# A change to a kernel

A Trainium2 kernel in raw Bass. Each change is traced through the code before it is run; then its result is given, and at the end why.

## The inputs

From the reference program:

~~~python
D_MODEL = 2048
BATCH = 1
SEQ = 256
DEPTH = 1
RMS_EPS = 1e-6
ROPE_THETA = 10000.0
MIX_WIDTH = D_MODEL
HG_WIDTH = MIX_WIDTH // 2
HG_DK = 128
HG_DV = 128
HG_HEADS = HG_WIDTH // HG_DV
HG_CHUNK = 64
NSA_WIDTH = MIX_WIDTH - HG_WIDTH
NSA_DH = 64
NSA_HEADS = NSA_WIDTH // NSA_DH
NSA_KV = 2
NSA_REP = NSA_HEADS // NSA_KV
CMP_LEN = 32
CMP_STRIDE = 16
CMP_HIDDEN = 256
SEL_LEN = 64
SEL_TOP = 16
WINDOW = 512
Q_BLOCK = 128
MEM_LEN = 256
X_HEADS = 4
X_DH = 128
D_FF = ((8 * D_MODEL // 3) + 255) // 256 * 256
IN_SIZES = (HG_HEADS * HG_DK, HG_HEADS * HG_DK, HG_WIDTH, HG_WIDTH,
            NSA_WIDTH,
            NSA_KV * NSA_DH, NSA_KV * NSA_DH,
            NSA_KV * NSA_DH, NSA_KV * NSA_DH,
            NSA_KV * NSA_DH, NSA_KV * NSA_DH,
            NSA_HEADS * 3)
D_IN = sum(IN_SIZES)
kernel_name = "hybrid_hgrn2_nsa_macaron_layer"
~~~

The reference program's inputs, by name, type and shape:

~~~text
x: float32 [1, 256, 2048]
mem: float32 [1, 256, 2048]
positions: int32 [1, 256]
ffn1_norm: float32 [1, 2048]
ffn1_w_gate: float32 [1, 2048, 5632]
ffn1_w_up: float32 [1, 2048, 5632]
ffn1_w_down: float32 [1, 5632, 2048]
mix_norm: float32 [1, 2048]
w_in: float32 [1, 2048, 5936]
hgrn_lb_logits: float32 [2, 1024]
hgrn_out_norm: float32 [1, 1024]
nsa_cmp_pe: float32 [1, 32, 64]
nsa_cmp_k_w1: float32 [1, 2048, 256]
nsa_cmp_k_w2: float32 [1, 256, 64]
nsa_cmp_v_w1: float32 [1, 2048, 256]
nsa_cmp_v_w2: float32 [1, 256, 64]
w_out: float32 [1, 2048, 2048]
xattn_norm: float32 [1, 2048]
mem_norm: float32 [1, 2048]
xattn_wq: float32 [1, 2048, 512]
xattn_wk: float32 [1, 2048, 512]
xattn_wv: float32 [1, 2048, 512]
xattn_wo: float32 [1, 512, 2048]
ffn2_norm: float32 [1, 2048]
ffn2_w_gate: float32 [1, 2048, 5632]
ffn2_w_up: float32 [1, 2048, 5632]
ffn2_w_down: float32 [1, 5632, 2048]
final_norm: float32 [2048]
~~~

## The kernel

This version passes the check below. Parts that the changes do not touch are left out, as marked.

~~~python
from contextlib import ExitStack
import concourse.bass as bass
from concourse import mybir
P = 128
F32 = mybir.dt.float32
F32R = mybir.dt.float32r
I32 = mybir.dt.int32
U8 = mybir.dt.uint8
ALU = mybir.AluOpType
ACT = mybir.ActivationFunctionType
AX_X = mybir.AxisListType.X
D = 2048
SEQ = 256
NT = SEQ // P
MEM = 256
EPS = 1e-6
D_FF = 5632
HG_HEADS, HG_D = 8, 128
HG_W = HG_HEADS * HG_D
NSA_HEADS, NSA_KV, DH = 16, 2, 64
REP = NSA_HEADS // NSA_KV
CMP_LEN, CMP_STRIDE, CMP_HIDDEN = 32, 16, 256
N_CMP = (SEQ - CMP_LEN) // CMP_STRIDE + 1
CPAD = 16
X_HEADS, X_DH = 4, 128
D_IN = 4 * HG_W + NSA_HEADS * DH + 6 * NSA_KV * DH + NSA_HEADS * 3
C_NSA = 4 * HG_W
C_KV = NSA_HEADS * DH
C_GATE = C_KV + 6 * NSA_KV * DH
W_NSA = C_GATE + NSA_HEADS * 3
W_Z = (W_NSA + 63) // 64 * 64
NEG = -1e30
TWO_PI = 6.283185307179586
PI_A = 6.28125
PI_B = 0.00193500518798828125
PI_C = TWO_PI - PI_A - PI_B
ROUND = 12582912.0
NW = 512
KT_U = 2
SLOTS = 4
KD = D // P
KF = D_FF // P
U_G = KD // KT_U
U_D = KF // KT_U
FF_CHUNKS = D_FF // NW
D_CHUNKS = D // NW
IN_GROUPS = ([(C_NSA + C_KV, NW), (C_NSA + C_KV + NW, D_IN - C_NSA - C_KV - NW),
# ... lines 48 to 51 left out
U_IN = U_DN1 + U_D * D_CHUNKS
CMP = -1
MID = ([(g, j) for g in range(5) for j in range(U_G)] + [(5, j) for j in range(6)]
       + [(CMP, j) for j in range(U_G)] + [(5, j) for j in range(6, U_G)]
       + [(g, j) for g in range(6, len(IN_GROUPS)) for j in range(U_G)])
OUT_ORDER = ([(n, j) for n in (0, 1) for j in (4, 5)] + [(n, j) for n in (0, 1) for j in (6, 7)]
             + [(n, j) for n in (2, 3) for j in (4, 5, 6, 7)])
OUT_NSA = len(OUT_ORDER)
OUT_COLS = (2, 3, 0, 1)
OUT_ORDER += [(n, j) for n in OUT_COLS for j in range(4)]
U_CMP = U_IN + MID.index((CMP, 0))
U_OUT = U_IN + len(MID)
FILL_ROPE, FILL_ROPED, FILL_Q, FILL_K, FILL_CMP = 1, 2, 2, 2, U_G
FILL_HID, FILL_KV, FILL_SC, FILL_PC = 2, 2, 2, 4
_LEFT = (len(MID) - 4 * U_G - 8 * FILL_ROPE - FILL_ROPED - FILL_Q - FILL_K - FILL_CMP - FILL_HID - FILL_KV - FILL_SC
         - FILL_PC)
SLOTS_U, SLOTS_ALL = 35, 36
ITEM_UNITS = [_LEFT * (i + 1) // SLOTS_U - _LEFT * i // SLOTS_U for i in range(SLOTS_U)]
HG_STEPS = 3 + 2 * 7
HG_FILL = (0, 1, 2, 4, 6, 8, 10, 12, 14, 16)
assert U_IN + 4 * U_G + 8 * FILL_ROPE + FILL_ROPED + FILL_Q + FILL_K == U_CMP
U_MEMK = U_OUT + U_G * D_CHUNKS
U_XQ = U_MEMK + U_G
U_MEMV = U_XQ + U_G
U_XO = U_MEMV + U_G
U_XOG = X_HEADS // KT_U
MEMT_AT = (7, 9, 15)
X_AT, X_SQ = (6, 8, 9, 10), (5, 7, 9, 11)
WARM = 16
FIRST = 2
U_GU2 = U_XO + U_XOG * D_CHUNKS
GATE2 = -2
XO_GATE = ((0, 0), (0, 1), (1, 0), (1, 1), (2, 0), (2, 1), (GATE2, 0), (GATE2, 1), (3, 0), (3, 1))
assert len(XO_GATE) == U_XOG * D_CHUNKS + 2
U_DN2 = U_GU2 + 2 * U_G * FF_CHUNKS
U_END = U_DN2 + U_D * D_CHUNKS
B_H1 = 0
B_MIXN = B_H1 + FF_CHUNKS
B_MIX = B_MIXN + 4
B_XAN = B_MIX + 2
B_KX = B_XAN + 4
B_F2N = B_KX + 1
B_H2 = B_F2N + 4
V_F1, V_MIX, V_XA, V_MEM, V_F2, V_LB, V_PE, V_HG = 0, 16, 32, 48, 64, 80, 96, 112
V_ROWS = 120
C_ACT = 768
N_F1, N_MEM, N_MIX, N_XA, N_F2, N_FIN = range(6)
LEVELS = [1, 2, 4, 8, 16, 32, 64]
CB = 32
N_IN = 5
def layer_program(nc, a, c, out):
    with ExitStack() as ctx:
        def sem(name):
            return ctx.enter_context(nc.semaphore(name))
        arena = ctx.enter_context(nc.sbuf_tensor("arena", [P, 206 * 1024], U8))
        base = (nc.sbuf_base - 206 * 1024 + 63) // 64 * 64
        at = [base]
        def put(name, shape, dt, size=4):
            n = size
            for s in shape[1:]:
                n *= s
            t = nc.alloc_sbuf_tensor_at(name, shape, dt, offset=at[0])
            at[0] += (n + 31) // 32 * 32
            return t
        x = put("x", [P, NT, D], F32)
        at_xT = [at[0]]
        xT_hi = put("xT_hi", [P, KD, SEQ], F32R)
        xT_lo = put("xT_lo", [P, KD, SEQ], F32R)
        xt_end = at[0]
        w_raw_at = at[0]
        w_raw = put("w_raw", [P, SLOTS, KT_U, NW], F32)
        w_hi = put("w_hi", [P, SLOTS, KT_U, NW], F32R)
        w_lo = put("w_lo", [P, SLOTS, KT_U, NW], F32R)
        ang_at = at[0]
        sg = put("silu_gate", [P, NT, NW], F32)
        hb = put("ff_hidden", [P, NT, NW], F32)
        keep = at[0]
        kxT = put("kxT", [P, X_HEADS, MEM], F32)
# ... lines 130 to 132 left out
        memt_raw = [nc.alloc_sbuf_tensor_at(f"memt_raw{i}", [P, 4, MEM], F32, offset=keep + 4096 * i) for i in range(2)]
        ident = put("ident", [P, P], F32)
        causal = put("causal", [P, SEQ], F32)
        cmp_add = put("cmp_add", [P, NT, N_CMP], F32)
        cmp_mul = put("cmp_mul", [P, NT, N_CMP], F32)
        diag_blk = put("diag_blk", [P, REP], F32)
        inv_f = put("inv_f", [P, DH // 2], F32)
        pos_i = put("pos_i", [P, NT], I32)
        pos_f = put("pos_f", [P, NT], F32)
        vec = put("vec", [P, V_ROWS], F32)
        sin_t = put("sin_t", [P, NT, DH // 2], F32)
        cos_t = put("cos_t", [P, NT, DH // 2], F32)
        ang = nc.alloc_sbuf_tensor_at("ang", [P, 4, NT, DH // 2], F32, offset=ang_at)
        ss = put("ss", [P, 6, NT, 4], F32)
        var = put("var", [P, 6, NT], F32)
        std = put("std", [P, 6, NT], F32)
        rstd = put("rstd", [P, 6, NT], F32)
        lb_w = put("lb_w", [P, 5, HG_HEADS], F32)
        w2 = put("w2", [P, 2, 2, DH], F32)
        at[0] = (at[0] - w_raw_at + 511) // 512 * 512 + w_raw_at
        ff = at[0]
        ffT_hi = put("ffT_hi", [P, KF, SEQ], F32R)
        ffT_lo = put("ffT_lo", [P, KF, SEQ], F32R)
        ff_end = at[0]
        assert ff_end <= base + 206 * 1024, ff_end - base
        def place(name, shape, off, dt=F32):
            n = 1 if dt == U8 else 4
            for s in shape[1:]:
                n *= s
            assert ff + off + n <= ff_end, name
            return nc.alloc_sbuf_tensor_at(name, shape, dt, offset=ff + off)
        xt_raw = place("xt_raw", [P, KD, SEQ], 0)
        warm_up = place("warm_up", [P, P], 16384)
        z_qf = place("z_qf", [P, NT, 2 * HG_W], 0)
        z_ig = place("z_ig", [P, NT, 2 * HG_W], 16384)
        z_n = place("z_n", [P, NT, W_Z], 32768)
        o1 = 32768 + 4 * NT * W_Z
# ... lines 170 to 195 left out
        def place_xt(name, shape):
            n = 4
            for d in shape[1:]:
                n *= d
            t_ = nc.alloc_sbuf_tensor_at(name, shape, F32, offset=xt[0])
            xt[0] += n
            assert xt[0] <= xt_end, name
            return t_
# ... lines 204 to 210 left out
        att = place("att", [P, HG_HEADS, NT, P], 0)
        att_x = place("att_x", [P, HG_HEADS, P], 8192)
        att_c = place("att_c", [P, HG_HEADS, NT, CB], 12288)
        lvl_f32 = place("lvl_f32", [P, N_IN * CB // 2 + CB], 86016)
        lvl_mask = place("lvl_mask", [P, N_IN, CB // 2], 88064, U8)
        ident_c = lvl_f32[:, N_IN * CB // 2:]
        qx = place("qx", [P, NT, X_HEADS * X_DH], 16384)
        qxT = place("qxT", [P, X_HEADS, SEQ], 20480)
        mix_hi = place("mix_hi", [P, KD // 2, SEQ], 0, F32R)
        mix_lo = place("mix_lo", [P, KD // 2, SEQ], 8192, F32R)
        px = place("px", [P, X_HEADS, NT, MEM], 0)
        pxT = place("pxT", [P, X_HEADS, MEM // P, SEQ], 8192)
        xst = place("xst", [P, 3, X_HEADS, NT], 45056)
        OX = 40
        MEM_T = 28
        psum = ctx.enter_context(nc.psum_tensor("psum", [P, 8, 512], F32))
        pair = [psum[:, 0:2, :], psum[:, 2:4, :]]
        turn = [psum[:, 4:6, :].rearrange("p b (k t) -> p (b k) t", t=SEQ),
                psum[:, 6:8, :].rearrange("p b (k t) -> p (b k) t", t=SEQ)]
        gate2 = psum[:, 6:8, :]
        hturn = [psum[:, 4 + 2 * b:6 + 2 * b, :].rearrange("p b (k t) -> p (b k) t", t=SEQ) for b in range(2)]
        w_loaded = [sem(f"w_loaded{i}") for i in range(SLOTS)]
        w_hi_ready = sem("w_hi_ready")
        w_lo_ready = sem("w_lo_ready")
        unit_done = sem("unit_done")
# ... lines 236 to 352 left out
        block = ctx.enter_context(nc.Block())
        def cols(w, j, c0, width):
            return w[KT_U * P * j:KT_U * P * (j + 1), c0:c0 + width].rearrange("(k p) n -> p k n", p=P)
        def dyn_cols(w, j, chunk):
            return w[KT_U * P * j:KT_U * P * (j + 1), bass.ts(chunk, NW)].rearrange("(k p) n -> p k n", p=P)
        @block.sync
        def _(sp):
            def load(u, slot, src, first=False):
                if not first:
                    sp.wait_ge(w_lo_ready, u - (SLOTS - 1))
                sp.dma_start(w_raw[:, slot, :, 0:src.shape[2]], src).then_inc(w_loaded[slot], 16)
            def load_mem(i):
                sp.dma_start(mem_x[i % 2][:], a["mem"][:, i * NW:(i + 1) * NW].rearrange("(t p) n -> p t n", p=P))\
                  .then_inc(mem_loaded[i % 2], 16)
            def load_memt(i):
                sp.dma_start(memt_raw[i % 2][:], a["memt"][4 * P * i:4 * P * (i + 1), :].rearrange("(k p) t -> p k t", p=P))\
                  .then_inc(memt_loaded[i % 2], 16)
            def load_xt(j):
                sp.dma_start(xt_raw[:, KT_U * j:KT_U * j + KT_U, :],
                             a["xt"][KT_U * P * j:KT_U * P * (j + 1), :].rearrange("(k p) t -> p k t", p=P))\
                  .then_inc(xt_loaded[j], 16)
            def gate_up(u0, wg, wu, k0):
                for k in range(k0, 2 * U_G):
                    w, j = (wg, wu)[k // U_G], k % U_G
# ... lines 377 to 396 left out
            def down(u0, w):
                for n in range(D_CHUNKS):
                    for j in range(U_D):
                        u = u0 + U_D * n + j
                        if u == U_DN1:
                            load_mem(0)
                            load_mem(1)
                        if u in (U_DN1 + 20, U_DN1 + 21):
                            sp.wait_ge(mem_sq, u - U_DN1 - 19)
                            load_mem(u - U_DN1 - 18)
                        load(u, u % SLOTS, cols(w, j, n * NW, NW))
            sp.dma_start(vec[:], a["vec"]).then_inc(vec_loaded, 16)
            gate_up(U_GU1, a["g1"], a["u1"], 0)
            down(U_DN1, a["d1"])
# ... lines 411 to 448 left out
        def _(act):
            chain = [0]
            def link(ins):
                chain[0] += 1
                ins.then_inc(act_step, 1)
                act.wait_ge(act_step, chain[0])
            def split(u, slot, turn_no, first=False):
                act.wait_ge(w_loaded[slot], 16 * turn_no)
                if not first:
                    act.wait_ge(unit_done, u - (SLOTS - 1))
                nc.scalar.activation(w_hi[:, slot], w_raw[:, slot], ACT.Copy).then_inc(w_hi_ready, 1)
            def step(u):
                if u + SLOTS < U_END:
                    split(u + SLOTS, u % SLOTS, u // SLOTS + 2)
            mid = [0]
            def fill(n):
                for _ in range(n):
                    step(U_IN + mid[0])
                    mid[0] += 1
            def take(b, pos, dst, kt, scale=None, junk=None):
                act.wait_ge(turned, b + 1)
                if scale is None:
                    nc.scalar.activation(dst[:, kt:kt + 4, :] if isinstance(kt, int) else dst[:, bass.ts(kt[0], 4), :],
                                         turn[pos], ACT.Copy).then_inc(turn_hi, 1)
                    return
                for j in range(4):
                    last = nc.scalar.activation(dst[:, kt + j, :], turn[pos][:, j, :], ACT.Copy,
                                                scale=vec[:, scale + j:scale + j + 1])
                last.then_inc(turn_hi, 1)
            def squares(src, norm, n):
                for t in range(NT):
                    last = nc.scalar.activation(sg[:, t, :], src[:, t, n * NW:(n + 1) * NW], ACT.Square,
                                                accum_out=ss[:, norm, t, n:n + 1])
                last.then_inc(sq_done, 1)
                sq[0] += 1
                act.wait_ge(sq_done, sq[0])
            sq = [0]
            def root(norm):
                act.wait_ge(var_ready, norm + 1)
                nc.scalar.activation(std[:, norm, :], var[:, norm, :], ACT.Sqrt).then_inc(std_ready, 1)
            def load_table(i):
                if i == 0:
                    act.dma_start(pos_i[:], a["pos"].rearrange("(t p) -> p t", p=P), allow_slow_non_contiguous=True)\
                       .then_inc(const_loaded, 16)
                elif i < 6:
                    dst, name = ((inv_f, "inv_f"), (causal, "causal"), (cmp_add, "cmp_add"), (cmp_mul, "cmp_mul"),
                                 (diag_blk, "diag_blk"))[i - 1]
                    act.dma_start(dst[:], c[name]).then_inc(const_loaded, 16)
                else:
                    act.dma_start(w2[:, i - 6], a[("kw2", "vw2")[i - 6]].rearrange("(k p) n -> p k n", p=P))\
                       .then_inc(const_loaded, 16)
            def split_cols(dst, kt, src, k0, scale, done, count=4):
                for j in range(count):
                    last = nc.scalar.activation(dst[:, kt + j, :], src[:, k0 + j, :], ACT.Copy,
                                                scale=vec[:, scale + j:scale + j + 1])
                last.then_inc(done, 1)
            def split_x(j):
                act.wait_ge(xt_loaded[j], 16)
                split_cols(xT_hi, KT_U * j, xt_raw, KT_U * j, V_F1 + KT_U * j, xs_hi, KT_U)
            def split_mem(n):
                act.wait_ge(memt_loaded[n % 2], 16 * (n // 2 + 1))
                split_cols(ffT_hi, MEM_T + 4 * n, memt_raw[n % 2], 0, V_MEM + 4 * n, memt_hi)
            def mem_squares(n):
                act.wait_ge(mem_loaded[n % 2], 16 * (n // 2 + 1))
                for t in range(NT):
                    last = nc.scalar.activation(sg[:, t, :], mem_x[n % 2][:, t, :], ACT.Square,
                                                accum_out=ss[:, N_MEM, t, n:n + 1])
                last.then_inc(mem_sq, 1)
                act.wait_ge(mem_sq, n + 1)
            act.wait_ge(warm, 1)
            nc.scalar.activation(std[:, N_F1, :], std[:, N_F1, :], ACT.Copy)
            act.wait_ge(vec_loaded, 16)
            for j in range(FIRST):
                for k in range(KT_U):
# ... lines 523 to 527 left out
                    nc.scalar.activation(xT_hi[:, kt, :], xt_raw[:, kt, :], ACT.Copy,
                                         scale=vec[:, V_F1 + kt:V_F1 + kt + 1]).then_inc(xs_hi if last else first_hi, 1)
                    if j == 0:
                        act.wait_ge(w_loaded[0] if k else w_first, 16)
# ... lines 532 to 581 left out
            def ffn_down(u0, norm, b_h, b_x, s_x, xr):
                for n in range(D_CHUNKS):
# ... lines 584 to 604 left out
                    if b_x is None and n == D_CHUNKS - 1:
                        nc.scalar.activation(std[:, norm, :], rstd[:, N_F2, :], ACT.Sqrt)
                        for t in range(NT):
# ... lines 608 to 613 left out
                            nc.scalar.activation(x[:, t, C_ACT:D - NW], x[:, t, C_ACT:D - NW], ACT.Copy,
                                                 scale=rstd[:, norm, t:t + 1]).then_inc(out_scaled, 1)
                        return
                    act.wait_ge(x_ready, xr + n + 1)
# ... lines 618 to 630 left out
            for b in range(2):
                act.wait_ge(q_turned, b + 1)
                nc.scalar.activation(qT[:, 4 * b:4 * b + 4, :], turn[b], ACT.Copy).then_inc(q_taken, 1)
            fill(FILL_Q)
            act.wait_ge(k_turned, 1)
            nc.scalar.activation(kT[:].rearrange("p b g s -> p (b g) s"), turn[0], ACT.Copy).then_inc(k_taken, 1)
            act.wait_ge(blk_ready, 1)
            nc.scalar.activation(blk_hi[:], blk[:], ACT.Copy).then_inc(blk_hi_ready, 1)
            fill(FILL_K)
            fill(FILL_CMP)
# ... lines 641 to 648 left out
            nc.scalar.activation(scT[:].rearrange("p s q -> p (s q)"), psum[:, 6:8, :].rearrange("p b n -> p (b n)"),
                                 ACT.Copy).then_inc(sc_copied, 1)
            for t in range(NT):
                act.wait_ge(sc_ready, t + 1)
                nc.scalar.activation(pc[:, t, :], pc[:, t, :], ACT.Exp, scale=DH ** -0.5).then_inc(ec_ready, 1)
            fill(FILL_PC)
            act.wait_ge(pc_turned, 1)
            nc.scalar.activation(pcT[0:REP * N_CMP], psum[0:REP * N_CMP, 6, :].rearrange("p (t g s) -> p t g s", t=NT, g=2),
                                 ACT.Copy).then_inc(pcT_ready, 1)
            def width(i):
                return P if i < 8 else 2 * P
            def exps(i):
                t, h0 = i // 8, 2 * (i % 8)
                act.wait_ge(s_taken, i + 1)
                for hh in range(2):
                    for b in range(2):
                        w = width(i)
                        r = prob[i % 3][:, hh, b * w:(b + 1) * w]
                        last = nc.scalar.activation(r, r, ACT.Exp, scale=DH ** -0.5,
                                                    bias=mx[:, t, h0 + hh, b:b + 1],
                                                    accum_out=sm[:, t, h0 + hh, b:b + 1])
                last.then_inc(e_ready, 1)
            def takeT(m):
                act.wait_ge(p_turned, m + 1)
                if m >= 2:
                    act.wait_ge(pv_done, m - 1)
                w = 2 * width(m // 2)
                nc.scalar.activation(probT[:, m % 2, 0:w], psum[:, 6, 0:w], ACT.Copy).then_inc(pT_ready, 1)
            def take_pair(i):
                act.wait_ge(p_turned, 2 * i + 2)
                if i:
                    act.wait_ge(pv_done, 2 * i)
                nc.scalar.activation(probT[:, :, 0:2 * P], psum[:, 6, :].rearrange("p (x s) -> p x s", x=2),
                                     ACT.Copy).then_inc(pT_ready, 2)
            hg_at = [0]
            def recurrence_step():
# ... lines 685 to 694 left out
                elif k == 1:
                    for b in range(2):
                        act.wait_ge(hq_turned, b + 1)
                        nc.scalar.activation(qfT[:, 4 * b:4 * b + 4, :], hturn[b], ACT.Copy).then_inc(hq_taken, 1)
                elif k == 2:
                    act.wait_ge(z_ready, len(IN_GROUPS))
# ... lines 701 to 722 left out
            def out_fill(n):
                for _ in range(n):
                    step(U_OUT + out_at[0])
                    out_at[0] += 1
            def slot(q):
                if q < SLOTS_U:
                    fill(ITEM_UNITS[q])
                else:
                    out_fill(1)
            def take_o(k):
                t, g = k // 2, k % 2
                act.wait_ge(pv_done, REP * (k + 1))
                nc.scalar.activation(nsa_hi[:, 4 * g:4 * g + 4, t * P:(t + 1) * P],
                                     psum[:, 7, :].rearrange("p (j s) -> p j s", s=P), ACT.Copy).then_inc(o_hi, 1)
            for i in range(18):
                if 2 <= i < 10:
# ... lines 739 to 758 left out
            nc.scalar.activation(att_x[:].rearrange("p h s -> p (h s)"),
                                 psum[:, 6:8, :].rearrange("p b n -> p (b n)"), ACT.Copy).then_inc(cross_taken, 1)
            out_fill(1)
            for t in range(NT):
# ... lines 763 to 794 left out
            for j in range(U_G):
                step(U_XQ + j)
                if j == 2:
                    act.wait_ge(turned, B_KX + 1)
                    nc.scalar.activation(kxT[:, 0:2, :], turn[0][:, 0:2, :], ACT.Copy).then_inc(turn_hi, 1)
            step(U_MEMV)
            step(U_MEMV + 1)
            act.wait_ge(qx_turned, 1)
            nc.scalar.activation(qxT[:], turn[0], ACT.Copy).then_inc(qx_taken, 1)
            step(U_MEMV + 2)
            for h in range(X_HEADS):
                act.wait_ge(xm_ready, h + 1)
                for t in range(NT):
                    last = nc.scalar.activation(px[:, h, t, :], psum[:, 4 + h, t * MEM:(t + 1) * MEM], ACT.Exp,
                                                scale=X_DH ** -0.5, bias=xst[:, 0, h, t:t + 1],
                                                accum_out=xst[:, 1, h, t:t + 1])
                last.then_inc(xe_ready, 1)
                if h % 2:
                    step(U_MEMV + 3 + h // 2)
            for h in range(X_HEADS):
                act.wait_ge(xp_turned, h + 1)
                nc.scalar.activation(pxT[:, h].rearrange("p k s -> p (k s)"), psum[:, 4 + h, :], ACT.Copy)\
                  .then_inc(xpT_ready, 1)
                if h % 2:
                    step(U_MEMV + 5 + h // 2)
            act.wait_ge(unit_done, U_MEMV + U_G)
            nc.scalar.activation(vx[:, 1, :], pair[0][:, 1, :], ACT.Copy, scale=rstd[:, N_MEM, 1:2]).then_inc(vx_ready, 1)
            step(U_MEMV + 7)
            for i in range(2):
                act.wait_ge(xo_done, i + 1)
                nc.scalar.activation(ffT_hi[:, OX + 2 * i:OX + 2 * i + 2, :], turn[0][:, 2 * i:2 * i + 2, :], ACT.Copy)\
                  .then_inc(xo_hi, 1)
            for i in range(4):
                step(U_XO + i)
            take(B_F2N, 0, xT_hi, 0, V_F2)
            step(U_XO + 4)
            step(U_XO + 5)
            take(B_F2N + 1, 0, xT_hi, 4, V_F2 + 4)
            step(U_XO + 6)
            act.wait_ge(x_ready, 8 + 1)
            squares(x, N_F2, 0)
            step(U_XO + 7)
            take(B_F2N + 2, 0, xT_hi, 8, V_F2 + 8)
# ... lines 838 to 844 left out
        def _(dve):
            chain = [0]
            def link(ins):
                chain[0] += 1
                ins.then_inc(dve_step, 1)
                dve.wait_ge(dve_step, chain[0])
            def split(u, slot):
                dve.wait_ge(w_hi_ready, u + 1)
                nc.vector.tensor_tensor(w_lo[:, slot], w_raw[:, slot], w_hi[:, slot].bitcast(F32), ALU.subtract)\
                  .then_inc(w_lo_ready, 1)
            def step(u):
                if u + SLOTS < U_END:
                    split(u + SLOTS, u % SLOTS)
            mid = [0]
            def fill(n):
                for _ in range(n):
# ... lines 861 to 864 left out
                    if g != CMP and j == U_G - 1:
                        c0, width = IN_GROUPS[g]
                        dst, d0 = ((z_n, c0 - C_NSA) if c0 >= C_NSA else
                                   (z_ig, c0 - 2 * HG_W) if c0 >= 2 * HG_W else (z_qf, c0))
                        dve.wait_ge(unit_done, u + 1)
                        for t in range(NT):
                            last = nc.vector.tensor_scalar(dst[:, t, d0:d0 + width], pair[g % 2][:, t, 0:width],
                                                           rstd[:, N_MIX, t:t + 1], None, ALU.mult)
                        last.then_inc(z_ready, 1)
            def take(b, pos, lo, klo, hi, khi, scale=None):
                dve.wait_ge(turn_hi, b + 1)
                if scale is None:
                    dyn = not isinstance(klo, int)
                    lo_v = lo[:, bass.ts(klo[0], 4), :] if dyn else lo[:, klo:klo + 4, :]
                    hi_v = hi[:, bass.ts(khi[0], 4), :] if dyn else hi[:, khi:khi + 4, :]
                    nc.vector.tensor_tensor(lo_v, turn[pos], hi_v.bitcast(F32), ALU.subtract).then_inc(turn_lo, 1)
                    return
                for j in range(4):
                    last = nc.vector.scalar_tensor_tensor(
                        out=lo[:, klo + j, :], in0=turn[pos][:, j, :], scalar=vec[:, scale + j:scale + j + 1],
                        in1=hi[:, khi + j, :].bitcast(F32), op0=ALU.mult, op1=ALU.subtract)
                last.then_inc(turn_lo, 1)
            def variance(norm, sq, done=None):
                dve.wait_ge(done or sq_done, sq)
                link(nc.vector.tensor_reduce(var[:, norm, :], ss[:, norm], AX_X, ALU.add))
                nc.vector.tensor_scalar(var[:, norm, :], var[:, norm, :], 1.0 / D, EPS, ALU.mult, ALU.add)\
                  .then_inc(var_ready, 1)
            def inverse(norm):
                dve.wait_ge(std_ready, norm + 1)
                nc.vector.reciprocal(rstd[:, norm, :], std[:, norm, :]).then_inc(rstd_ready, 1)
                dve.wait_ge(rstd_ready, norm + 1)
            def split_cols(lo, klo, src, k0, hi, khi, scale, done, count=4):
                for j in range(count):
                    last = nc.vector.scalar_tensor_tensor(
                        out=lo[:, klo + j, :], in0=src[:, k0 + j, :], scalar=vec[:, scale + j:scale + j + 1],
                        in1=hi[:, khi + j, :].bitcast(F32), op0=ALU.mult, op1=ALU.subtract)
                last.then_inc(done, 1)
            def split_x(j):
                dve.wait_ge(xs_hi, j + 1)
                k = KT_U * j
                split_cols(xT_lo, k, xt_raw, k, xT_hi, k, V_F1 + k, xs_lo, KT_U)
            def split_mem(n):
                dve.wait_ge(memt_hi, n + 1)
                split_cols(ffT_lo, MEM_T + 4 * n, memt_raw[n % 2], 0, ffT_hi, MEM_T + 4 * n, V_MEM + 4 * n, memt_lo)
            def lower_bound_args():
                l0, l1 = vec[:, V_LB:V_LB + 8], vec[:, V_LB + 8:V_LB + 16]
                link(nc.vector.tensor_tensor(lb_w[:, 4, :], l0, l1, ALU.max))
                nc.vector.tensor_tensor(lb_w[:, 0, :], l0, lb_w[:, 4, :], ALU.subtract)
                nc.vector.tensor_tensor(lb_w[:, 1, :], l1, lb_w[:, 4, :], ALU.subtract).then_inc(lb_exp, 1)
            def lower_bound():
                dve.wait_ge(lb_exp, 2)
                link(nc.vector.tensor_tensor(lb_w[:, 4, :], lb_w[:, 2, :], lb_w[:, 3, :], ALU.add))
                link(nc.vector.reciprocal(lb_w[:, 4, :], lb_w[:, 4, :]))
                link(nc.vector.tensor_tensor(lb_w[:, 0, :], lb_w[:, 2, :], lb_w[:, 4, :], ALU.mult))
                link(nc.vector.tensor_scalar(lb_w[:, 1, :], lb_w[:, 0, :], -1.0, 1.0, ALU.mult, ALU.add))
# ... lines 920 to 936 left out
            for j in range(FIRST):
                for k in range(KT_U):
# ... lines 939 to 946 left out
                    if last:
                        lo.then_inc(xs_lo, 1)
                        dve.wait_ge(w_hi_ready, j + 1)
                    else:
# ... lines 951 to 956 left out
            def ffn_up(u0, norm, b_h, b_x3, s_x3, base_c, sq):
# ... lines 958 to 980 left out
                with dve.Fori(1, FF_CHUNKS) as ch:
                    body(ch, False)
            def residual(src, n, factor):
                for t in range(NT):
                    xc = x[:, t, n * NW:(n + 1) * NW]
                    last = nc.vector.scalar_tensor_tensor(out=xc, in0=src[:, t, :], scalar=factor, in1=xc,
                                                          op0=ALU.mult, op1=ALU.add)
                last.then_inc(x_ready, 1)
# ... lines 989 to 1054 left out
            dve.wait_ge(blk_hi_ready, 1)
            nc.vector.tensor_tensor(blk_lo[:], blk[:], blk_hi[:].bitcast(F32), ALU.subtract).then_inc(blk_lo_ready, 1)
            fill(FILL_K)
            fill(FILL_CMP)
# ... lines 1059 to 1080 left out
            for t in range(NT):
# ... lines 1082 to 1092 left out
                link(nc.vector.tensor_reduce(cm, p3, AX_X, ALU.max))
                nc.vector.tensor_tensor(p3, p3, cm.unsqueeze(2).broadcast_to(sh), ALU.subtract).then_inc(sc_ready, 1)
            for t in range(NT):
                p3 = pc[:, t, :].rearrange("p (h n) -> p h n", n=N_CMP)
# ... lines 1097 to 1133 left out
            def take_o(k):
                t, g = k // 2, k % 2
                dve.wait_ge(o_hi, k + 1)
                nc.vector.tensor_tensor(nsa_lo[g][:, :, t * P:(t + 1) * P],
                                        psum[:, 7, :].rearrange("p (j s) -> p j s", s=P),
                                        nsa_hi[:, 4 * g:4 * g + 4, t * P:(t + 1) * P].bitcast(F32),
                                        ALU.subtract).then_inc(o_taken, 1)
            out_at = [0]
            def out_fill(n):
                for _ in range(n):
                    i = out_at[0]
                    out_at[0] += 1
                    if i < OUT_NSA and OUT_ORDER[i] in ((0, 7), (1, 7)):
                        c = OUT_ORDER[i][0]
                        dve.wait_ge(unit_done, U_OUT + i + 1)
                        for t in range(NT):
                            xc = x[:, t, c * NW:(c + 1) * NW]
                            last = nc.vector.tensor_tensor(xc, pair[c][:, t, :], xc, ALU.add)
                        last.then_inc(x_part, 1)
                    step(U_OUT + i)
            hg_at = [0]
            def recurrence_step():
# ... lines 1156 to 1208 left out
                nc.vector.copy_predicated(
                    a5[:, :, :, 1, :], m4.broadcast_to([P, 8, CB // (2 * m), m]),
                    psum[:, 4 + n % 4, 0:4 * CB].rearrange("p (c b m) -> p c b m", c=8, m=m)).then_inc(lv_taken, 1)
            def slot(q):
                if q < SLOTS_U:
                    fill(ITEM_UNITS[q])
                else:
                    out_fill(1)
# ... lines 1217 to 1276 left out
            for j in range(U_G):
                step(U_XQ + j)
                if j == 2:
                    dve.wait_ge(turn_hi, B_KX + 1)
                    nc.vector.tensor_copy(kxT[:, 2:4, :], turn[0][:, 2:4, :]).then_inc(turn_lo, 1)
            dve.wait_ge(unit_done, U_XQ + U_G)
            for t in range(NT):
# ... lines 1284 to 1287 left out
            for h in range(X_HEADS):
                dve.wait_ge(xs_done, h + 1)
                link(nc.vector.tensor_reduce(xst[:, 2, h, :], psum[:, 4 + h, :].rearrange("p (t s) -> p t s", t=NT),
                                             AX_X, ALU.max))
                nc.vector.tensor_scalar(xst[:, 0, h, :], xst[:, 2, h, :], -X_DH ** -0.5, None, ALU.mult)\
                  .then_inc(xm_ready, 1)
            for h in range(X_HEADS):
                dve.wait_ge(xe_ready, h + 1)
                link(nc.vector.reciprocal(xst[:, 2, h, :], xst[:, 1, h, :]))
                for t in range(NT):
                    last = nc.vector.tensor_scalar(px[:, h, t, :], px[:, h, t, :], xst[:, 2, h, t:t + 1], None, ALU.mult)
                last.then_inc(xp_ready, 1)
                if h % 2:
                    step(U_MEMV + 3 + h // 2)
            for j in range(5, U_G - 1):
                step(U_MEMV + j)
            dve.wait_ge(unit_done, U_MEMV + U_G)
            nc.vector.tensor_scalar(vx[:, 0, :], pair[0][:, 0, :], rstd[:, N_MEM, 0:1], None, ALU.mult).then_inc(vx_ready, 1)
            step(U_MEMV + U_G - 1)
            for i in range(2):
                dve.wait_ge(xo_hi, i + 1)
                nc.vector.tensor_tensor(ffT_lo[:, OX + 2 * i:OX + 2 * i + 2, :], turn[0][:, 2 * i:2 * i + 2, :],
                                        ffT_hi[:, OX + 2 * i:OX + 2 * i + 2, :].bitcast(F32),
                                        ALU.subtract).then_inc(xo_lo, 1)
            def residual_xo(n, u):
                dve.wait_ge(unit_done, u + 1)
                residual(pair[(n + 1) % 2], n, 1.0)
            step(U_XO)
            residual_xo(0, U_XO + 1)
            step(U_XO + 1)
            step(U_XO + 2)
            residual_xo(1, U_XO + 3)
            step(U_XO + 3)
            take(B_F2N, 0, xT_lo, 0, xT_hi, 0, V_F2)
            step(U_XO + 4)
# ... lines 1323 to 1352 left out
        def _(pool):
            for n in range(2 * len(LEVELS) - 2):
                m = LEVELS[n // 2]
                hs = slice(4 * (n % 2), 4 * (n % 2) + 4)
                t4 = tots[m][:, hs].rearrange("p h (b x) -> p (h b) x", x=2)
                if n < 2:
                    pool.wait_ge(kf_ready, n + 1)
                else:
                    pool.wait_ge(tot_ready, n - 1)
                nc.gpsimd.tensor_tensor(tots[2 * m][:, hs].rearrange("p h b -> p (h b)"),
                                        t4[:, :, 0], t4[:, :, 1], ALU.mult).then_inc(tot_ready, 1)
            pool.wait_ge(hq_turned, 2)
            pool.wait_ge(tot_ready, 2 * len(LEVELS) - 2)
            for i, (r0, r1, c0, c1) in enumerate(((CB, 2 * CB, 0, CB), (3 * CB, P, 2 * CB, 3 * CB), (2 * CB, P, 0, 2 * CB))):
                if i:
                    pool.wait_ge(att_zeroed, i)
                nc.gpsimd.memset(att[r0:r1, :, :, c0:c1].rearrange("p h t s -> p (h t) s"), 0.0).then_inc(att_zeroed, 1)
        @block.tensor
        def _(pe):
            def unit(u, slot, hi, khi, lo, klo, dst, width, first, last, by_tile=False):
                if by_tile:
                    pe.wait_ge(first_lo, u + 1)
                else:
                    pe.wait_ge(w_lo_ready, u + 1)
                for kk in range(KT_U):
                    if by_tile and kk:
                        pe.wait_ge(xs_lo, u + 1)
                        pe.wait_ge(w_lo_ready, u + 1)
                    for t in range(NT):
                        ts = slice(t * P, (t + 1) * P)
                        passes = ((hi[:, khi + kk, ts], w_hi), (hi[:, khi + kk, ts], w_lo), (lo[:, klo + kk, ts], w_hi))
                        for n, (act_t, w) in enumerate(passes):
                            mm = nc.tensor.matmul(dst[:, t, 0:width], act_t, w[:, slot, kk, 0:width],
                                                  start=(first and kk == 0 and n == 0),
                                                  stop=(last and kk == KT_U - 1 and n == 2))
                mm.then_inc(unit_done, 1)
            def half_unit(u, k0, dst, t, last):
                if t == 0:
                    pe.wait_ge(w_lo_ready, u + 1)
                ts = slice(t * P, (t + 1) * P)
                for kk in range(KT_U):
                    passes = ((ffT_hi[:, k0 + kk, ts], w_hi), (ffT_hi[:, k0 + kk, ts], w_lo), (ffT_lo[:, k0 + kk, ts], w_hi))
                    for n, (act_t, w) in enumerate(passes):
                        mm = nc.tensor.matmul(dst[:, t, :], act_t, w[:, u % SLOTS, kk, :], start=False,
                                              stop=(last and kk == KT_U - 1 and n == 2))
                if last:
                    mm.then_inc(fin_done, 1)
            def batch(b, pos, src, wait_taken=True):
                if wait_taken:
                    pe.wait_ge(turn_lo, b)
                for j in range(4):
                    for t in range(NT):
                        tr = nc.tensor.transpose(turn[pos][:, j, t * P:(t + 1) * P], src(j, t), ident[:])
                tr.then_inc(turned, 1)
            def x_tiles(n):
                return lambda j, t: x[:, t, (4 * n + j) * P:(4 * n + j + 1) * P]
# ... lines 1409 to 1568 left out
            def scores(i):
                t, h0 = i // 8, 2 * (i % 8)
                w = P if t == 0 else 2 * P
                if i:
                    pe.wait_ge(s_taken, i)
                for hh in range(2):
                    h = h0 + hh
                    r = slice((h % 2) * DH, (h % 2 + 1) * DH)
                    for b in range(2):
                        mm = nc.tensor.matmul(psum[:, 4 + hh, b * w:(b + 1) * w], qT[r, h // 2, t * P:(t + 1) * P],
                                              kT[r, b, h // REP, 0:w], start=True, stop=True)
                mm.then_inc(s_done, 1)
            def turn_p(m):
                i, hh = m // 2, m % 2
                w = P if i < 8 else 2 * P
                pe.wait_ge(p_ready, i + 1)
                if m == 0:
                    pe.wait_ge(pcT_ready, 1)
                else:
                    pe.wait_ge(pT_ready, m)
                for k in range(2 * w // P):
                    tr = nc.tensor.transpose(psum[:, 6, k * P:(k + 1) * P], prob[i % 3][:, hh, k * P:(k + 1) * P], ident[:])
                tr.then_inc(p_turned, 1)
            def turn_pair(i):
                pe.wait_ge(p_ready, i + 1)
                pe.wait_ge(pcT_ready, 1)
                if i:
                    pe.wait_ge(pT_ready, 2 * i)
                for c in range(4):
                    tr = nc.tensor.transpose(psum[:, 6, c * P:(c + 1) * P],
                                             prob[i % 3][:, c // 2, (c % 2) * P:(c % 2 + 1) * P], ident[:])
                tr.then_inc(p_turned, 2)
# ... lines 1601 to 1622 left out
            def turn_qf(b, col):
                for j in range(4):
                    for t in range(NT):
                        c0 = col + (4 * b + j) * HG_D
                        tr = nc.tensor.transpose(hturn[b][:, j, t * P:(t + 1) * P], z_qf[:, t, c0:c0 + HG_D], ident[:])
                return tr
# ... lines 1629 to 1680 left out
            def out_fill(n):
                for _ in range(n):
# ... lines 1683 to 1700 left out
                    unit(u, u % SLOTS, mix_hi, 2 * j, mix_lo, 2 * j, pair[c % 2], NW, c < 2 and j == 0, j == 3)
            def slot(q):
                if q < SLOTS_U:
                    fill(ITEM_UNITS[q])
                else:
                    out_fill(1)
# ... lines 1707 to 1737 left out
            for t in range(NT):
                if t:
                    pe.wait_ge(cross_taken, 1)
                for h in range(HG_HEADS):
# ... lines 1742 to 1744 left out
                    if t == 1:
                        mm = nc.tensor.matmul(dst, att_x[:, h, :], z_ig[:, 0, vs], start=False, stop=True)
                mm.then_inc(ho_done, 1)
            out_fill(3)
            pe.wait_ge(mix_ready, 1)
            for m in range(2):
                batch(B_MIX + m, m,
                      lambda j, t: z_ig[:, t, HG_W + (4 * m + j) * P:HG_W + (4 * m + j + 1) * P], False)
            out_fill(1)
            for i in range(D_CHUNKS):
                out_fill(3)
                if i:
                    pe.wait_ge(x_ready, 4 + i)
                    batch(B_XAN + i - 1, 0, x_tiles(OUT_COLS[i - 1]))
                out_fill(1)
            pe.wait_ge(x_ready, 4 + 3)
            for j in range(U_G):
                if j % 2 == 0:
                    pe.wait_ge(memt_lo, j // 2 + 1)
                u = U_MEMK + j
                unit(u, u % SLOTS, ffT_hi, MEM_T + 2 * j, ffT_lo, MEM_T + 2 * j, pair[0], NW, j == 0, j == U_G - 1)
                if j == 3:
                    pe.wait_ge(x_ready, 8)
                    batch(B_XAN + 3, 0, x_tiles(OUT_COLS[3]))
            pe.wait_ge(x_ready, 8)
            for j in range(U_G):
                if j == 0:
                    pe.wait_ge(turn_lo, B_XAN + 4)
                u = U_XQ + j
                unit(u, u % SLOTS, xT_hi, 2 * j, xT_lo, 2 * j, pair[1], NW, j == 0, j == U_G - 1)
                if j == 1:
                    pe.wait_ge(kv_taken, 1)
                    batch(B_KX, 0, lambda h, t: hb[:, t, h * P:(h + 1) * P])
            def value_unit(j):
                u = U_MEMV + j
                unit(u, u % SLOTS, ffT_hi, MEM_T + 2 * j, ffT_lo, MEM_T + 2 * j, pair[0], NW, j == 0, j == U_G - 1)
            value_unit(0)
            value_unit(1)
            pe.wait_ge(qx_ready, 1)
            pe.wait_ge(turn_lo, B_KX + 1)
            for h in range(X_HEADS):
                for t in range(NT):
                    tr = nc.tensor.transpose(turn[0][:, h, t * P:(t + 1) * P], qx[:, t, h * X_DH:(h + 1) * X_DH], ident[:])
            tr.then_inc(qx_turned, 1)
            value_unit(2)
            pe.wait_ge(qx_taken, 1)
            for h in range(X_HEADS):
                for t in range(NT):
                    mm = nc.tensor.matmul(psum[:, 4 + h, t * MEM:(t + 1) * MEM], qxT[:, h, t * P:(t + 1) * P],
                                          kxT[:, h, :], start=True, stop=True)
                mm.then_inc(xs_done, 1)
            value_unit(3)
            value_unit(4)
            for h in range(X_HEADS):
                pe.wait_ge(xp_ready, h + 1)
                for k in range(MEM // P):
# ... lines 1801 to 1866 left out
def kernel(**inputs):
# ... lines 1868 to 1887 left out
    for name, value in laid.items():
        arrays["in_" + name] = np.ascontiguousarray(value)
        given[name] = nc.dram_tensor("in_" + name, arrays["in_" + name].shape,
                                     mybir.dt.from_np(arrays["in_" + name].dtype), kind="ExternalInput").ap()
    for name, value in constants().items():
        arrays["c_" + name] = value
        tables[name] = nc.dram_tensor("c_" + name, value.shape, mybir.dt.from_np(value.dtype),
                                      kind="ExternalInput").ap()
    out = nc.dram_tensor("out", (SEQ, D), F32, kind="ExternalOutput").ap()
# ... lines 1897 to 1900 left out
~~~

## The check

Each version is built for the chip and then run in the instruction-level simulator with its race detector on. The run must end, and the outputs must be finite and agree with the reference within bounds. A version can fail by a data race, a semaphore race, a deadlock, NaN or inf, wrong values, a read of memory that it has not written, or a refusal by the build. The simulator fills memory that was never written with NaN and refuses most reads of bytes that still belong to an earlier tile. The race detector takes semaphore waits and drains, with what follows from them, as order. Queue order serves between TensorE's matmuls and transposes, except in the row-tile case below; on another engine it does not order a compute instruction's write after an earlier compute instruction's read, whatever the distance. It also counts as data races, when nothing orders them, two engines on one PSUM bank and 32-partition quadrant, reads included; two matmuls from different row tiles of one tiling mode into one bank and quadrant; and two Pool instructions in which different Q7 cores both read or both write the same 16 partitions, the cores being counted from each operand's start partition. A wait on an engine's compute instruction covers its earlier compute instructions. Most reads of SBUF or PSUM bytes last written under another tensor's name are refused, padding included.

## Change 1, to the kernel above

~~~diff
--- before.py
+++ after.py
@@ -103,8 +103,8 @@
     with ExitStack() as ctx:
         def sem(name):
             return ctx.enter_context(nc.semaphore(name))
-        arena = ctx.enter_context(nc.sbuf_tensor("arena", [P, 206 * 1024], U8))
-        base = (nc.sbuf_base - 206 * 1024 + 63) // 64 * 64
+        arena = ctx.enter_context(nc.sbuf_tensor("arena", [P, 212800], U8))
+        base = (nc.sbuf_base - 212800 + 63) // 64 * 64
         at = [base]
         def put(name, shape, dt, size=4):
             n = size
@@ -151,10 +151,11 @@
         w2 = put("w2", [P, 2, 2, DH], F32)
         at[0] = (at[0] - w_raw_at + 511) // 512 * 512 + w_raw_at
         ff = at[0]
-        ffT_hi = put("ffT_hi", [P, KF, SEQ], F32R)
-        ffT_lo = put("ffT_lo", [P, KF, SEQ], F32R)
+        ffT_hi = put("ffT_hi", [P, KF, SEQ + 8], F32R)
+        at[0] += 256
+        ffT_lo = put("ffT_lo", [P, KF, SEQ + 8], F32R)
         ff_end = at[0]
-        assert ff_end <= base + 206 * 1024, ff_end - base
+        assert ff_end <= base + 212800, ff_end - base
         def place(name, shape, off, dt=F32):
             n = 1 if dt == U8 else 4
             for s in shape[1:]:
@@ -220,7 +221,7 @@
         mix_lo = place("mix_lo", [P, KD // 2, SEQ], 8192, F32R)
         px = place("px", [P, X_HEADS, NT, MEM], 0)
         pxT = place("pxT", [P, X_HEADS, MEM // P, SEQ], 8192)
-        xst = place("xst", [P, 3, X_HEADS, NT], 45056)
+        xst = place("xst", [P, 3, X_HEADS, NT], 46592)
         OX = 40
         MEM_T = 28
         psum = ctx.enter_context(nc.psum_tensor("psum", [P, 8, 512], F32))
@@ -468,7 +469,7 @@
             def take(b, pos, dst, kt, scale=None, junk=None):
                 act.wait_ge(turned, b + 1)
                 if scale is None:
-                    nc.scalar.activation(dst[:, kt:kt + 4, :] if isinstance(kt, int) else dst[:, bass.ts(kt[0], 4), :],
+                    nc.scalar.activation(dst[:, kt:kt + 4, 0:SEQ] if isinstance(kt, int) else dst[:, bass.ts(kt[0], 4), 0:SEQ],
                                          turn[pos], ACT.Copy).then_inc(turn_hi, 1)
                     return
                 for j in range(4):
@@ -499,7 +500,7 @@
                        .then_inc(const_loaded, 16)
             def split_cols(dst, kt, src, k0, scale, done, count=4):
                 for j in range(count):
-                    last = nc.scalar.activation(dst[:, kt + j, :], src[:, k0 + j, :], ACT.Copy,
+                    last = nc.scalar.activation(dst[:, kt + j, 0:SEQ], src[:, k0 + j, :], ACT.Copy,
                                                 scale=vec[:, scale + j:scale + j + 1])
                 last.then_inc(done, 1)
             def split_x(j):
@@ -822,7 +823,7 @@
             step(U_MEMV + 7)
             for i in range(2):
                 act.wait_ge(xo_done, i + 1)
-                nc.scalar.activation(ffT_hi[:, OX + 2 * i:OX + 2 * i + 2, :], turn[0][:, 2 * i:2 * i + 2, :], ACT.Copy)\
+                nc.scalar.activation(ffT_hi[:, OX + 2 * i:OX + 2 * i + 2, 0:SEQ], turn[0][:, 2 * i:2 * i + 2, :], ACT.Copy)\
                   .then_inc(xo_hi, 1)
             for i in range(4):
                 step(U_XO + i)
@@ -875,8 +876,8 @@
                 dve.wait_ge(turn_hi, b + 1)
                 if scale is None:
                     dyn = not isinstance(klo, int)
-                    lo_v = lo[:, bass.ts(klo[0], 4), :] if dyn else lo[:, klo:klo + 4, :]
-                    hi_v = hi[:, bass.ts(khi[0], 4), :] if dyn else hi[:, khi:khi + 4, :]
+                    lo_v = lo[:, bass.ts(klo[0], 4), 0:SEQ] if dyn else lo[:, klo:klo + 4, 0:SEQ]
+                    hi_v = hi[:, bass.ts(khi[0], 4), 0:SEQ] if dyn else hi[:, khi:khi + 4, 0:SEQ]
                     nc.vector.tensor_tensor(lo_v, turn[pos], hi_v.bitcast(F32), ALU.subtract).then_inc(turn_lo, 1)
                     return
                 for j in range(4):
@@ -896,8 +897,8 @@
             def split_cols(lo, klo, src, k0, hi, khi, scale, done, count=4):
                 for j in range(count):
                     last = nc.vector.scalar_tensor_tensor(
-                        out=lo[:, klo + j, :], in0=src[:, k0 + j, :], scalar=vec[:, scale + j:scale + j + 1],
-                        in1=hi[:, khi + j, :].bitcast(F32), op0=ALU.mult, op1=ALU.subtract)
+                        out=lo[:, klo + j, 0:SEQ], in0=src[:, k0 + j, :], scalar=vec[:, scale + j:scale + j + 1],
+                        in1=hi[:, khi + j, 0:SEQ].bitcast(F32), op0=ALU.mult, op1=ALU.subtract)
                 last.then_inc(done, 1)
             def split_x(j):
                 dve.wait_ge(xs_hi, j + 1)
@@ -1306,8 +1307,8 @@
             step(U_MEMV + U_G - 1)
             for i in range(2):
                 dve.wait_ge(xo_hi, i + 1)
-                nc.vector.tensor_tensor(ffT_lo[:, OX + 2 * i:OX + 2 * i + 2, :], turn[0][:, 2 * i:2 * i + 2, :],
-                                        ffT_hi[:, OX + 2 * i:OX + 2 * i + 2, :].bitcast(F32),
+                nc.vector.tensor_tensor(ffT_lo[:, OX + 2 * i:OX + 2 * i + 2, 0:SEQ], turn[0][:, 2 * i:2 * i + 2, :],
+                                        ffT_hi[:, OX + 2 * i:OX + 2 * i + 2, 0:SEQ].bitcast(F32),
                                         ALU.subtract).then_inc(xo_lo, 1)
             def residual_xo(n, u):
                 dve.wait_ge(unit_done, u + 1)
@@ -1369,7 +1370,7 @@
                 nc.gpsimd.memset(att[r0:r1, :, :, c0:c1].rearrange("p h t s -> p (h t) s"), 0.0).then_inc(att_zeroed, 1)
         @block.tensor
         def _(pe):
-            def unit(u, slot, hi, khi, lo, klo, dst, width, first, last, by_tile=False):
+            def unit(u, slot, hi, khi, lo, klo, dst, width, first, last, by_tile=False, back=False):
                 if by_tile:
                     pe.wait_ge(first_lo, u + 1)
                 else:
@@ -1380,10 +1381,13 @@
                         pe.wait_ge(w_lo_ready, u + 1)
                     for t in range(NT):
                         ts = slice(t * P, (t + 1) * P)
-                        passes = ((hi[:, khi + kk, ts], w_hi), (hi[:, khi + kk, ts], w_lo), (lo[:, klo + kk, ts], w_hi))
+                        hi_t, lo_t = hi[:, khi + kk, ts], lo[:, klo + kk, ts]
+                        passes = ((hi_t, w_hi), (hi_t, w_lo), (lo_t, w_hi))
                         for n, (act_t, w) in enumerate(passes):
-                            mm = nc.tensor.matmul(dst[:, t, 0:width], act_t, w[:, slot, kk, 0:width],
-                                                  start=(first and kk == 0 and n == 0),
+                            to, of = dst[:, t, 0:width], w[:, slot, kk, 0:width]
+                            if back:
+                                to, of = to[:, ::-1], of[:, ::-1]
+                            mm = nc.tensor.matmul(to, act_t, of, start=(first and kk == 0 and n == 0),
                                                   stop=(last and kk == KT_U - 1 and n == 2))
                 mm.then_inc(unit_done, 1)
             def half_unit(u, k0, dst, t, last):
@@ -1762,7 +1766,8 @@
                 if j % 2 == 0:
                     pe.wait_ge(memt_lo, j // 2 + 1)
                 u = U_MEMK + j
-                unit(u, u % SLOTS, ffT_hi, MEM_T + 2 * j, ffT_lo, MEM_T + 2 * j, pair[0], NW, j == 0, j == U_G - 1)
+                unit(u, u % SLOTS, ffT_hi, MEM_T + 2 * j, ffT_lo, MEM_T + 2 * j, pair[0], NW, j == 0, j == U_G - 1,
+                     back=True)
                 if j == 3:
                     pe.wait_ge(x_ready, 8)
                     batch(B_XAN + 3, 0, x_tiles(OUT_COLS[3]))
@@ -1777,7 +1782,8 @@
                     batch(B_KX, 0, lambda h, t: hb[:, t, h * P:(h + 1) * P])
             def value_unit(j):
                 u = U_MEMV + j
-                unit(u, u % SLOTS, ffT_hi, MEM_T + 2 * j, ffT_lo, MEM_T + 2 * j, pair[0], NW, j == 0, j == U_G - 1)
+                unit(u, u % SLOTS, ffT_hi, MEM_T + 2 * j, ffT_lo, MEM_T + 2 * j, pair[0], NW, j == 0, j == U_G - 1,
+                     back=True)
             value_unit(0)
             value_unit(1)
             pe.wait_ge(qx_ready, 1)
~~~

### Trace

**Step 1, the hunks in order.**
- Arena: 210944 bytes per partition become 212800, and `base` follows.
- `ffT_hi` and `ffT_lo`: row pitch goes from 256 to 264 elements, with a 256-byte gap between them. The assert limit moves.
- `xst`: offset 45056 becomes 46592.
- ACT `take`, `split_cols` and the xo copy: destinations cut to `0:SEQ`.
- DVE `take`, `split_cols` and the xo subtraction: the same cut.
- PE `unit`: new flag `back`, which reverses the output columns (PSUM) and the moving columns (`w_hi`/`w_lo`).
- Key units `U_MEMK + j` and value units `U_MEMV + j`: `back=True`, destination `pair[0]`, banks 0 and 1.
- No semaphore is added or removed.

**Step 2, space.** Each ffT is 44·264·4 = 46464 bytes, a multiple of 32. The pair with the gap takes 46464 + 256 + 46464 = 93184, against 90112. Before `ff`: x, xT_hi, xT_lo give 49152; the three weight rings give 49152 (98304); sg and hb give 8192 (106496); kxT gives 4096 (110592). `vx` is declared in omitted lines; its two 512-column rows would take 4096 (114688), which agrees with two `memt_raw` blocks at `keep`. The small tables: 512+1024+128+128+32+128+32+32+480+256+256+192+64+64+64+160+1024 = 4576, giving 119264. Relative to `w_raw_at` that is 70112, rounded to 70144, so `ff` = base + 119296. Then `ff_end` = 212480, and the assert limit is 212800: 320 bytes remain. The rounding of `base` adds at most 63 bytes, so the tensors stay inside the arena.

**Step 3, does the arena itself fit?** The Trainium skill (SBUF) gives 224 KiB less 16 KiB of scratch, about 208 KiB = 212992. The arena is 212800, leaving 192 bytes. No other printed SBUF allocation lies outside it. Any small builder constants would have to fit in 192 bytes; that is a narrow residual, not a shown failure.

**Step 4, does xst touch either ffT?** `xst` is 3·4·2·4 = 96 bytes, at 46592..46688. `ffT_hi` ends at 46464 and `ffT_lo` starts at 46464 + 256 = 46720. It sits wholly in the gap. px (0..8192), pxT (8192..16384), qx and qxT (16384..24576) stay clear too. DVE writes `xst[:, 2, h, :]` and `xst[:, 0, h, :]` before ACT reads the bias, through `xm_ready`. ACT writes `xst[:, 1, ...]` before DVE reads it, through `xe_ready`. Every byte read has been written under this name.

**Step 5, old contents under xst.** `z_n` runs from 32768 to 32768 + 8·1856 = 47616. Its t=1 row starts at 40192, so 46592 is column 1600, a key/value column. Could a reader of `z_n` still be running? DVE writes xst after `xs_done`, which PE raises after value units and long after the NSA products on its queue; DVE has also waited on `unit_done, U_XQ + U_G`, which covers earlier PE work. Closed for PE reads; reads by DVE or ACT of these columns are upstream of that same PE work.

**Step 6, the memory rows.** Row 28 of `ffT_hi` moves from 28672 to 28·1056 = 29568. Batch n=0 covers 29568..33760 (last row 31 from 32736), n=1 33792..37984, n=3 42240..46432. Batch 0 now enters `z_n` at 32768, the first q columns of t=0. Batch 3 now enters t=1 up to column 1560; the gates begin at column 1792, byte 47360. Are these live? Batch 0 formerly began at 28672, exactly `z_ig[:, 1, HG_W]`, which PE transposes in `batch(B_MIX + m, ...)`. In the new layout it still overlaps bytes 29568..32768 of that operand, so it must still follow those transposes, which themselves follow the NSA work and the recurrence. The q and kv columns were consumed before then. The exact `split_mem` call sites are left out, so only their printed dependence supports this.

**Step 7, the low half.** Row 28 of `ffT_lo` is 46720 + 29568 = 76288, formerly 73728. Batch 2 (rows 36..39) covers 84736..88928 and meets `lvl_f32` at 86016 and `lvl_mask` at 88064; formerly batch 3 met them. The recurrence that uses both ends before the mix transposes, so the earlier batch number does not bring them alive. The buffers in the omitted placement lines cannot be checked one by one. The last bytes, 90112..93184, belonged to nobody.

**Step 8, are all ffT accesses cut?** `split_cols` for j=0..3 writes `dst[:, kt+j, 0:256]` from a 256-wide `src`. On `xT_hi` the cut changes nothing. ACT `take` without scale writes four rows of 256 from `turn[pos]`, shape [P,4,256]; DVE `take` matches. With `bass.ts(kt[0], 4)` the dynamic pitch comes from the tensor shape, 4·264 elements. The scaled `take` keeps `:`; its printed uses are on `xT_hi`, width 256. PE reads `ts` slices 0..128 and 128..256, and `half_unit` does the same. The eight pad columns are written and read by no printed line. Starts are multiples of 4, as fp32r needs.

**Step 9, FFN reuse.** In FFN1, chunk 0 writes `ffT_hi` rows 0..3, up to 4·1056 = 4224, over `xt_raw`. The gate and up units of chunk 0 consume all 16 K-tiles first, after `xs_lo`, so the extra 128 bytes hold nothing live. In FFN2 chunk 10 rewrites rows 40..43, long after the XO units read them.

**Step 10, reversed matmul.** For output column 511−i the moving operand is weight column 511−i: `to[:, ::-1]` and `of[:, ::-1]` reverse the same axis over the same width 512. Each output column receives its own product, and reading `pair[0]` forward gives the ordinary order. Does PSUM accumulation survive? For j=0, kk=0, n=0, `start` clears the bank containing the start address. Reversed, that address is element 511, still within bank 0 for t=0 and bank 1 for t=1. All later passes up to j=7, kk=1, n=2 use the same reversed pattern and find their bits set. No forward matmul interleaves into `pair[0]`: XQ uses `pair[1]`, the turns use banks 4 to 7.

**Step 11, operand legality.** Only the last dim has step −1; dim 0 keeps the partition step. The stationary operand is unreversed and 128 columns wide. The PSUM page warns that non-contiguous patterns slow matmuls; that is speed. The Trainium skill says a negative step is allowed for the weight load's fast path and encodes `step_elem` generally, but does not say how the builder treats `[::-1]` on a moving fp32r operand. The footprint is the same bytes as before, so waits on `w_lo_ready`, `memt_lo` and `unit_done` protect the same regions.

**Step 12, weighing.** No printed line yields a race, a stale name or a wrong column. The riskiest new access is the reversed PSUM write with `start=True`, closed by both operands reversing the same 512 columns inside one bank. The remaining doubts are the 192 bytes of SBUF, builder acceptance of the reversed view, and the omitted placements. The forecast is a pass.

Verdict before the run: it passes the check (chance of passing: 77 in 100).

### Result

The version passed the check. It also gave the right result on a Trainium2 chip.

## Why change 1 passed

A near version read memory that it had not written, or went out of bounds:

~~~text
RuntimeError: Attempt to read data for sbuf tensor ffT_hi_82 (id: 40) accessed memory that's potentially conflicting with
  - xst_135 (line 164, 
~~~

From that version to this one:

~~~diff
--- before.py
+++ after.py
@@ -222,5 +222,5 @@
         px = place("px", [P, X_HEADS, NT, MEM], 0)
         pxT = place("pxT", [P, X_HEADS, MEM // P, SEQ], 8192)
-        xst = place("xst", [P, 3, X_HEADS, NT], 45056)
+        xst = place("xst", [P, 3, X_HEADS, NT], 46592)
         OX = 40
         MEM_T = 28
~~~

The place most easily broken is the scratch `xst`. Widening each row to `SEQ + 8` makes `ffT_hi` 44·264·4 = 46464 bytes. `place("xst", ..., 46592)` puts its 96 bytes at 46592..46688, inside the gap made by `at[0] += 256`; `ffT_lo` begins at 46720.

The near version kept 45056. Before the change that was the end of `ffT_hi` and the start of `ffT_lo` row 0, while the memory rows are 28 to 43. With the wider pitch, row 42 covers 44352..45408, so `xst` falls on its elements 176..199. DVE and ACT write `xst` once `xs_done` arrives, after `value_unit(2)`. `value_unit(7)` later reads `ffT_hi` rows 42 and 43. The message names a read of `ffT_hi` conflicting with `xst`; that this unit is the reader is likely. The deciding rule, that most reads of bytes last written under another tensor's name are refused, is the checker's; the row arithmetic is the code's. It would also be a real overwrite of memory data (not run on a chip).

The reversed product holds because `to[:, ::-1]` and `of[:, ::-1]` reverse the same 512 columns, and the start address stays in the same bank, which is what the PSUM page says `first_mm` clears.

The trace in hindsight. Step 4 decided it: 46464 ≤ 46592 and 46688 ≤ 46720, recounted. Step 12 ranked the reversed PSUM write as the riskiest access; the near run shows that the position of `xst` was at least as fragile. Steps 2, 6 and 7 rest partly on left-out lines: the size of `vx`, the `split_mem` call sites and the hidden placements. The result settles the open doubts: the 192 bytes left in SBUF are enough, and the build accepts a step of −1 on the moving fp32r operand and on the PSUM output. The chip run gave the right result too.

To carry over. When a padded row pitch moves a tensor's end, recompute every fixed byte offset placed over it, and compare each with the rows still to be read while the overlaid buffer is in use.
